# A change to a kernel

A Trainium2 kernel in raw Bass. Each change is traced through the code before it is run; then its result is given, and at the end why.

## The inputs

From the reference program:

~~~python
D_MODEL = 1024
BATCH = 1
SEQ = 1024
DEPTH = 1
CONV_CH = D_MODEL // 2
CONV_WIDTH = 31
N_HEADS = 8
HEAD_DIM = 64
ATTN_WIDTH = N_HEADS * HEAD_DIM
D_FF = ((8 * D_MODEL // 3 + 255) // 256) * 256
Q_BLOCK = 128
EPS = 1e-6
COL_SIZES = (2 * CONV_CH,
             ATTN_WIDTH,
             ATTN_WIDTH,
             ATTN_WIDTH,
             N_HEADS,
             D_MODEL,
             D_MODEL)
IN_COLS = sum(COL_SIZES)
COL_SPLITS = tuple(int(s) for s in np.cumsum(COL_SIZES)[:-1])
CTX_LEN = 256
GRID_W = 64
ATTN_HEADS = 4
ATTN_HEAD_DIM = 64
ATTN_V_DIM = 2 * ATTN_HEAD_DIM
ATTN_QK_W = ATTN_HEADS * 2 * ATTN_HEAD_DIM
ATTN_V_W = ATTN_HEADS * ATTN_V_DIM
CONV_W = 512
CONV_K = 3
MIX_W = ATTN_V_W + CONV_W
PROJ_W = 2 * ATTN_QK_W + ATTN_V_W + 3 * CONV_W
ROPE_BASE = 10000.0
ROT_AXIS = ATTN_HEAD_DIM // 2
N_EXPERTS = 16
CAP_FACTOR = 2
D_EXPERT = 1024
_drawn_inputs = setup_inputs
def setup_inputs(seed=0):
    out = dict(first_inputs(seed))
    for name, value in second_inputs(seed + 1).items():
        if name != "x":
            out[name + "_2"] = value
    return out
def setup_inputs(seed=0):
    import zlib
    import numpy as np
    out = dict(_drawn_inputs(seed))
    spreads = {}
    factors = {'g_conv_ln': 3.253,
     'b_conv_ln': 3.644,
     'g_q': 5.788,
     'g_k': 4.73,
     'norm_post_ffn_2': 4.774,
     'lambda_q1_2': 3.608,
     'lambda_q2_2': 8.0,
     'lambda_k2_2': 8.0,
     'subln_g_2': 5.965}
    for name, (base, spread) in spreads.items():
        noise = np.random.default_rng([zlib.crc32(name.encode()), seed]).standard_normal(out[name].shape)
        drawn = base * np.exp(spread * noise) if base else spread * noise
        out[name] = __import__('jax').numpy.asarray(drawn.astype(out[name].dtype))
    for name, factor in factors.items():
        out[name] = (out[name] * factor).astype(out[name].dtype)
    return out
~~~

## The kernel

This version passes the check below. Parts that the changes do not touch are left out, as marked.

~~~python
from contextlib import ExitStack
import numpy as np
import concourse.bass as bass
from concourse import mybir
ALU = mybir.AluOpType
ACT = mybir.ActivationFunctionType
F32 = mybir.dt.float32
F32R = mybir.dt.float32r
U32 = mybir.dt.uint32
AX = mybir.AxisListType
P = 128
S = 1024
D = 1024
NT = S // P
# ... lines 15 to 20 left out
MISC = 1720
HALVES = (slice(0, 512), slice(512, 1024))
SHARED = (
    (("cols_T", 2), ("pj_mm", 32)),
    (("n1_T", 16), ("cum_mm", 1), ("qk_T", 32), ("ga_mm", 16), ("gb_mm", 16), ("n2_T", 16), ("ffu_mm", 4),
     ("a2_qk1", 32), ("sl_mm", 1)),
    (("glu_mm", 16), ("fg_mm", 2), ("fg_T", 1), ("pj_half", 32)),
    (("at_pTa", 64), ("ada_mm", 12), ("a2_pv", 32), ("mc_T", 1), ("xm_T", 8), ("ex_mm", 192)),
    (("at_pv", 64), ("ya_mm", 16), ("res_k", 3), ("md_T", 1), ("cx_T", 8), ("kc_mm", 4), ("n3_T", 16),
     ("a2_qk0", 32)),
    (("at_oT", 32), ("ln_sum", 2), ("ln_var", 2), ("yc_mm", 16), ("res_mm", 52), ("vc_mm", 4), ("qk2_mm", 16),
     ("v2_mm", 16), ("cv2_mm", 24), ("a2_pT", 96), ("rt_mm", 8), ("aff_T", 4), ("top_T", 1), ("AB_mm", 1),
     ("xs_T", 32), ("last_up", 1)),
    (("at_pTd", 32), ("ffg_mm", 4), ("a2_oT", 32), ("o2_mm", 8), ("hi_T", 32)),
    (("round", 2), ("n1_sq", 8), ("pj_v", 32), ("a2_val", 32), ("hi_hi", 32)),
    (("w_hi", 143), ("a2_exp1", 32)),
    (("n1_hi", 16), ("glu_sig", 8), ("cf", 1), ("fgT", 2), ("fg_a", 2), ("pj_sq", 32), ("a2_sq", 32), ("xm_a", 8),
     ("aff_exp", 2), ("h7_a", 1), ("e_hi", 192)),
    (("qk_ev", 32), ("a2_p", 96), ("ys", 30), ("n5_sq", 8), ("last_sq", 1)),
    (("at_exp", 64), ("ga", 16), ("gb", 16), ("ms_hi", 8), ("res_sq", 40), ("n3_hi", 16), ("c2_u", 8),
     ("a2_exp0", 32)),
    (("at_pta", 64), ("cn_hi", 8), ("n2_hi", 16), ("ffg", 4), ("vc", 4), ("qk2", 16), ("v2", 16), ("sk_hi", 24),
     ("o_hi", 8), ("o2_sq", 8), ("ex_silu", 32)),
    (("at_ot", 32), ("ln_sq", 8), ("ln_root", 2), ("os_hi", 4), ("cn", 8), ("n2_hat_a", 1),
     ("xc_sq", 2), ("cx_hi", 8), ("kc", 4), ("n3_a", 8), ("lm_exp", 1), ("mc_hi", 4)),
    (("mx_hi", 32), ("n4_sq", 8), ("xst_hi", 32)),
    (("n1_ms", 8), ("pj_nrm", 32), ("mx_lo", 32), ("o2_norm", 8)),
# ... lines 48 to 54 stand in the diff
     ("c2_m", 8), ("a2_max1", 32), ("n4_hat", 14)),
    (("at_rec", 64), ("ms_lo", 8), ("res", 52), ("subg", 1), ("lm", 5), ("a2_mix", 32), ("o2", 8), ("aff0", 5),
     ("tk_ix", 16), ("gT", 1), ("e_lo", 188), ("n5_hat", 8)),
    (("at_om", 64), ("ln_mid", 8), ("ln_rec", 2), ("mg_z", 16), ("n2_ms", 2), ("row_one", 2), ("mdr", 1),
     ("xc_ms", 2), ("md", 3), ("cx_lo", 8), ("rp", 8), ("mod_row", 3), ("sk_lo", 24), ("o_lo", 8), ("o2_ms", 8)),
    (("at_ptd", 32), ("ln_mul", 8), ("os_lo", 4), ("cn_lo", 8), ("mg_y", 16), ("n2_hat", 2), ("ffm", 4),
     ("xc_hat", 2), ("cx", 8), ("c2_o", 8), ("mc_lo", 4), ("sl", 1), ("lgs", 8), ("aff7", 5), ("tk", 32), ("ixf", 1),
     ("AB", 1), ("pick", 5), ("iT", 1), ("xst", 32), ("last_sum", 2), ("last_ms", 1), ("last_hat", 1),
     ("last_row", 1)),
    (("consts", 6), ("n1_inv", 8), ("zero", 1), ("qk_ones", 4), ("pj_inv", 32), ("a2_om", 32), ("anti", 2),
     ("o2_inv", 8), ("last_inv", 1)),
    (("pj_aug", 32), ("n2_inv", 2), ("xc_inv", 2), ("n3_inv", 2), ("a2_po", 64), ("n4_inv", 8), ("h7_p", 2),
     ("e_lp", 4), ("n5_inv", 8)),
)
def program(nc, a, out):
    with ExitStack() as ctx:
        Kernel(nc, ctx, a, out).emit()
class Stream:
    def __init__(self, name, raw, size):
        self.name, self.raw, self.size = name, raw, size
        self.items, self.done, self.slot, self.before, self.landed = [], [], [], [], []
        self.per_raw, self.made_hi, self.made_lo = [0] * len(raw), 0, 0
    def add(self, pieces, done):
        r = len(self.items) % len(self.raw)
        self.per_raw[r] += 16 * len(pieces)
        self.landed.append(self.per_raw[r])
        self.items.append(pieces)
# ... lines 82 to 92 left out
class Kernel:
# ... lines 94 to 101 left out
    def sem(self, name, count=None):
        chain = self.chain.get(name, ((name, 0),))
        first = chain[0][0]
        if first not in self.sems:
            self.sems[first] = self.ctx.enter_context(self.nc.semaphore(first))
        if count is None:
            return self.sems[first]
        before = [n for n, _ in chain].index(name)
        return self.sems[first], sum(c for _, c in chain[:before]) + count
# ... lines 111 to 119 left out
    def f(self, kb, *shape):
        return self.view(F32, kb, shape)
# ... lines 122 to 131 left out
    def memory(self):
        nc, a, m, f = self.nc, self.a, self.m, self.f
        self.base = base = (nc.sbuf_base + 31) // 32 * 32
        self.misc = nc.alloc_sbuf_tensor_at("misc", [P, MISC], F32, offset=base + 201 * 1024)
        self.ident_r, self.mask_r = [nc.alloc_sbuf_tensor_at(f"round{j}", [P, P], F32R, offset=base + 201 * 1024 + j * P * 4)
                                     for j in (0, 3)]
        self.ident = self.ident_r[:, 0:P].bitcast(F32)
        self.ps = self.ctx.enter_context(nc.psum_tensor("ps", [P, 8, 512], F32))
        dram = lambda n, *shape: nc.dram_tensor(n, shape, F32, kind="Internal").ap()
        self.xh_dram, self.ff_dram = dram("xhat_scratch", S, D), dram("ff_scratch", S, D)
        self.x3_dram, self.mod_dram = dram("x3_scratch", S, D), dram("mod_scratch", 2, 6 * D)
        self.x1_dram, self.hid_dram = dram("x1_scratch", S, D), dram("hid_scratch", 7 * FF // 2, 512)
        self.ffo_dram = dram("ffo_scratch", FF // 2, 2048)
        self.rows_dram = dram("rows_scratch", 4, D)
        self.x_in = a["x"].rearrange("o s d -> (o s) d")
        self.out_rows = self.out.rearrange("o s d -> (o s) d")
        self.eye, self.ones, self.tri, self.mask, self.nhalf = m(P), m(P), m(P), m(P), m(64)
        self.colsA, self.colsB, self.bfb, self.gqk = m(56), m(124), m(8), m(2)
        self.ss3, self.ss, self.inv = m(8, 3), m(8), m(8)
        self.cf = m(8, 2)
        self.two_eyes = m(8)
        o = self.mpos
        self.row_parts = [self.misc[:, o + j * P:o + (j + 1) * P] for j in range(2)] + [self.tri, self.mask]
        self.zf, self.zb, self.lf = m(64), m(64), m(64)
        self.Lp, self.cc, self.ncc = m(8, 8), m(8, 8), m(8, 8)
        self.rows_a, self.rows_b, self.crow = f(104, P), f(104.5, P), f(105, P)
        self.where, row = {}, 0
        for name, n in (("g_mix", 8), ("g_ffn", 8), ("norm_pre_mix_2", 8), ("norm_pre_ffn_2", 8), ("b_dw", 4),
                        ("g_conv_ln", 4), ("b_conv_ln", 4), ("conv_w", 12)):
# ... lines 161 to 167 stand in the diff
        self.SQ = [f(86.0625 + j, 256) for j in range(2)]
        self.OM = [f(88.0625, P), m(P)]
        self.PB = [f(89 + 4 * j, 1024) for j in range(2)]
        self.PT = [f(97 + 4 * j, 8, P) for j in range(2)]
        self.OT = f(105, 4, 1024)
        self.st4, self.iv4 = [m(4), m(4)], [m(4), m(4)]
        self.nmax, self.rsum, self.rinv = [m(1), m(1)], [m(1), m(1)], [m(1), m(1)]
        self.GA, self.rs = f(64, 8, 1024), f(96, 1024)
        self.CNh = [self.r((100, 193, 197, 165)[ct], 1024) for ct in range(4)]
        self.CNl = [self.r(137 + 4 * ct, 1024) for ct in range(4)]
        self.OTh, self.OTl = self.r(121, 4, 1024), self.r(105, 4, 1024)
        self.sg = [f(96 + 2 * j, 512) for j in range(2)]
        self.X, self.MS = f(105, 8, 1024), self.pair(0, 32, 8, 1024)
        self.jk = [[f(145 + 2 * j, 512) for j in range(2)], 2 * [f(165, 512)]]
        self.H2 = self.pair(0, 32, 8, 1024)
        self.first_tiles = [f(o, 512) for o in (140, 142, 145, 147)]
        self.second_tiles = [f(o, 512) for o in (149, 151)]
        self.out_raw = [f(o, 2048) for o in (137, 145, 193)]
        self.bq = [[f(96 + 8 * k + 2 * j, 512) for j in range(4)] for k in range(4)]
        piece = lambda k, j: self.r(96 + 8 * k + 2 * j, 512)
        self.TT = {"T1": [self.pair(64 + 2 * k, 72 + 2 * k, 512) for k in range(4)],
                   "T2": [self.pair(80 + 2 * k, 88 + 2 * k, 512) for k in range(4)],
                   "T3": [(piece(k, 0), piece(k, 1)) for k in range(4)],
                   "T4": [(piece(k, 2), piece(k, 3)) for k in range(4)]}
        self.snap1, self.snap16, self.snap165 = f(128, 512), [f(130, 512), f(132, 512)], f(134, 512)
        self.S1 = [f(136, 512), f(138, 512)]
        self.fraw = [[f(32 + 4 * k + 2, 512) for k in range(4)], [f(4 * k + 2, 512) for k in range(4)]]
# ... lines 195 to 244 left out
    def col(self, name, i):
        return self.colsA[:, self.where[name] + i:self.where[name] + i + 1]
# ... lines 247 to 254 left out
        for mt in range(4):
# ... lines 256 to 265 left out
        for mt in range(8):
# ... lines 267 to 269 left out
        for mt in range(8):
# ... lines 271 to 293 left out
        for mt in range(4):
# ... lines 295 to 306 left out
        for ct in range(4):
# ... lines 308 to 426 left out
        sp, a, sem = self.sp, self.a, self.sem
# ... lines 428 to 444 left out
        pool, sem = self.pool, self.sem
# ... lines 446 to 471 left out
    def pool_sums_load(self, m, j):
        n = self.SUM_SETS[j].index(m)
        if n:
            self.pool.wait_ge(*self.sem(f"t_out{j}", 16 * n))
# ... lines 476 to 478 left out
    def pool_sums_make(self, m, j):
        pool, sem = self.pool, self.sem
# ... lines 481 to 489 left out
        pool.dma_start(self.ffo_dram[m * P:(m + 1) * P, :], self.out_raw[j]).then_inc(sem(f"t_out{j}"), 16)
# ... lines 491 to 502 left out
    def act_rows(self):
        act, a, sem = self.act, self.a, self.sem
        vec = lambda v: v.rearrange("o (c p) -> (o c) p", p=P)
        for name in ("g_mix", "g_ffn", "norm_pre_mix_2", "norm_pre_ffn_2", "b_dw", "g_conv_ln", "b_conv_ln"):
# ... lines 507 to 511 left out
    def act_front(self):
        act, sem = self.act, self.sem
# ... lines 514 to 519 left out
        def high(n):
            half, f = n // 8, n % 8
            act.wait_ge(*sem("n1_T", n + 1))
            act.activation(self.HT[0][:, f, HALVES[half]], self.ps[:, self.n1_bank(n), :], ACT.Copy,
                           scale=self.col("g_mix", f)).then_inc(sem("n1_hi"), 1)
# ... lines 525 to 531 left out
        act.wait_ge(*sem("cols", 1))
# ... lines 533 to 540 left out
    def dve_front(self):
        dve, sem, ps = self.dve, self.sem, self.ps
# ... lines 543 to 548 left out
        def low(n):
            half, f = n // 8, n % 8
            dve.wait_ge(*sem("n1_hi", n + 1))
            dve.scalar_tensor_tensor(
                out=self.HT[1][:, f, HALVES[half]], in0=ps[:, self.n1_bank(n), :], scalar=self.col("g_mix", f),
                in1=self.HT[0][:, f, HALVES[half]].bitcast(F32), op0=ALU.mult, op1=ALU.subtract).then_inc(
                sem("n1_lo"), 1)
# ... lines 556 to 558 left out
        dve.tensor_copy(self.colsA, ps[:, 7, 0:56]).then_inc(sem("cols"), 1)
        dve.wait_ge(*sem("cols", 1))
# ... lines 561 to 578 left out
    def pe_front(self):
        pe, sem, ps, ident = self.pe, self.sem, self.ps, self.ident
# ... lines 581 to 588 left out
        for i in range(4):
            pe.wait_ge(*sem("n1_hat", i + 1))
            if i == 0:
                pe.wait_ge(*sem("cols", 1))
# ... lines 593 to 598 left out
    def pe_turn_rest(self):
        pe, sem = self.pe, self.sem
        for f in range(8):
            if f >= 6:
                pe.wait_ge(*sem("n1_lo", f + 3))
# ... lines 604 to 608 left out
    def pe_glu(self):
        pe, sem = self.pe, self.sem
        for mt in range(4):
            for part in range(2):
                (w,) = self.operand(self.ws, 2 * mt + part)
                for hf in range(2):
                    n = 4 * mt + 2 * part + hf
                    if n == 7:
                        pe.wait_ge(*sem("cols", 3))
                    elif n < 8:
                        pe.wait_ge(*sem("n1_lo", (1, 9)[n] if n < 2 else 16))
                    elif part == 0:
                        pe.wait_ge(*sem("glu_sig", 2 * (mt - 2) + hf + 1))
                    else:
                        pe.wait_ge(*sem("glu", 2 * (mt - 2) + hf + 1))
                    for k in range(8):
                        if n < 2:
                            pe.wait_ge(*sem("n1_lo", 8 * n + k + 1))
# ... lines 627 to 633 left out
    def pe_turn_taps(self):
        pe, sem, ps, ident = self.pe, self.sem, self.ps, self.ident
        pe.wait_ge(*sem("n1_lo", 16))
# ... lines 637 to 639 left out
    def act_glu(self):
        for mt in range(4):
            self.high(self.ws, 2 * mt + 3)
            for hf in range(2):
                n = 4 * mt + hf
                self.act.wait_ge(*self.sem("glu_mm", n + 1))
                self.act.activation(self.CA[:, mt, HALVES[hf]], self.ps[:, n % 8, :], ACT.Sigmoid).then_inc(
                    self.sem("glu_sig"), 1)
            self.high(self.ws, 2 * mt + 4)
    def dve_glu(self):
        for mt in range(4):
            self.low(self.ws, 2 * mt + 4)
            if mt == 1:
                self.dve.wait_ge(*self.sem("cols_T", 2))
                self.dve.tensor_copy(self.colsB, self.ps[:, 7, 64:188]).then_inc(self.sem("cols"), 1)
                self.dve.tensor_copy(self.cf.rearrange("p k r -> p r k"),
                                     self.ps[:, 7, 192:208].rearrange("p (r k) -> p r k", r=2)).then_inc(
                    self.sem("cols"), 1)
            for hf in range(2):
                n = 4 * mt + 2 + hf
                c = self.CA[:, mt, HALVES[hf]]
                self.dve.wait_ge(*self.sem("glu_sig", 2 * mt + 2))
                self.dve.wait_ge(*self.sem("glu_mm", n + 1))
                self.dve.tensor_tensor(c, self.ps[:, n % 8, :], c, ALU.mult).then_inc(self.sem("glu"), 1)
    def pe_forget(self):
        pe, sem, ps = self.pe, self.sem, self.ps
# ... lines 666 to 673 left out
    def pe_turn_forget(self):
        pe, sem, ps = self.pe, self.sem, self.ps
        pe.wait_ge(*sem("glu", 5))
        pe.wait_ge(*sem("fgT", 2))
        pe.wait_ge(*sem("fg_two", 1))
# ... lines 679 to 681 left out
    def act_forget(self):
        act, sem = self.act, self.sem
        act.wait_ge(*sem("cols", 3))
# ... lines 685 to 688 left out
            act.copy(self.fgT[0:16, HALVES[hf]], self.ps[0:16, hf, :]).then_inc(sem("fgT"), 1)
        self.high(self.ws, self.i_pj + 6)
        act.wait_ge(*sem("fg_d", 3))
        act.activation(self.zb, self.zb, ACT.Exp, scale=-1.0).then_inc(sem("fg_a"), 1)
        act.wait_ge(*sem("fg_a", 1))
        act.activation(self.zb, self.zb, ACT.Ln, bias=1.0).then_inc(sem("fg_a"), 1)
    def dve_forget(self):
        dve, sem = self.dve, self.sem
        dve.wait_ge(*sem("round", 1))
        dve.tensor_tensor(self.two_eyes[0:16, :], self.ident[0:16, 0:8], self.ident[0:16, 8:16], ALU.add).then_inc(
            sem("fg_two"), 1)
        self.low(self.ws, self.i_pj + 6)
        dve.wait_ge(*sem("fg_T", 1))
        by8 = lambda x: x.rearrange("p (a b) -> p a b", a=8)
        dve.tensor_tensor(by8(self.zf), by8(self.ps[:, 2, 0:64]),
                          self.bfb.rearrange("p (o b) -> p o b", o=1).to_broadcast([P, 8, 8]), ALU.add).then_inc(
            sem("fg_d"), 1)
        dve.wait_ge(*sem("fg_d", 1))
        dve.tensor_scalar(self.zb, self.zf, -1.0, None, ALU.mult).then_inc(sem("fg_d"), 1)
        dve.wait_ge(*sem("fg_d", 2))
        dve.tensor_tensor(self.zb, self.zb, self.zf, ALU.max).then_inc(sem("fg_d"), 1)
        dve.wait_ge(*sem("fg_a", 2))
        dve.scalar_tensor_tensor(out=self.lf, in0=self.zf, scalar=0.0, in1=self.zb, op0=ALU.min,
                                 op1=ALU.subtract).then_inc(sem("fg_d"), 1)
        for i in range(1, 8):
            dve.wait_ge(*sem("fg_d", 3 + i))
            dve.tensor_tensor(self.Lp[:, i, :], self.Lp[:, i - 1, :], self.lf[:, (i - 1) * 8:i * 8],
# ... lines 716 to 723 stand in the diff
                dve.wait_ge(*sem("cols", 3))
                for j in range(2):
                    dve.wait_ge(*sem(f"t_out{j}", 64))
# ... lines 727 to 737 stand in the diff
            self.pool.memset(self.QK[j][:, 0:2, 64:65], 1.0).then_inc(self.sem("qk_ones"), 1)
            self.pool.memset(self.QK[j][:, 2:4, 65:66], 1.0).then_inc(self.sem("qk_ones"), 1)
    def pe_cumulate(self):
        pe, sem, ps = self.pe, self.sem, self.ps
        pe.wait_ge(*sem("fg_d", 11))
        pe.wait_ge(*sem("glu", 7))
        self.mm(ps[:, 6, 0:64], self.ones, self.Lp.rearrange("p a b -> p (a b)"), True, False)
        self.mm(ps[:, 6, 0:64], self.tri, self.lf, False, True).then_inc(sem("cum_mm"), 1)
    def dve_cumulate(self):
        dve, sem = self.dve, self.sem
        dve.wait_ge(*sem("cum_mm", 1))
        dve.tensor_copy(self.cc.rearrange("p a b -> p (a b)"), self.ps[:, 6, 0:64]).then_inc(sem("cc"), 1)
        dve.tensor_scalar(self.ncc.rearrange("p a b -> p (a b)"), self.ps[:, 6, 0:64], -1.0, None,
                          ALU.mult).then_inc(sem("cc"), 1)
    UNITS = [(i, h) for i in range(NT) for h in range(2)]
    def wide_before(self, g, u):
        return 8 * g + max(0, u - 8)
    def tile_bank(self, t):
        return (5, 7)[t % 2]
    def scores_of(self, u):
        b0, kw = 2 * (u % 2), (self.UNITS[u][0] + 1) * P
        return b0, self.ps[:, b0:b0 + 1 + (kw > 512), :].rearrange("p a b -> p (a b)")[:, 0:kw]
    def unit(self, s, back):
        n = s - 4 - back
        return (n // 16, n % 16) if 0 <= n < 64 else (None, None)
    def tile(self, s, back):
# ... lines 764 to 773 left out
            self.pe_dense(s, 0)
            g, u = self.unit(s, 0)
            if g is not None:
                self.pe_scores(g, u)
            if s == 0:
                self.pe_turn_forget()
            g, u = self.unit(s, 2)
            if g is not None:
                self.pe_values(g, u)
            g, u = self.unit(s, 1)
            if g is not None:
                self.pe_turn_p(g, u, 0)
            self.pe_dense(s, 1)
            if s == 1:
                self.pe_cumulate()
            if g is not None and u >= 8:
                self.pe_turn_p(g, u, 1)
    def pe_dense(self, s, part):
        quarter = 2 * (s % 2) + part
        if s < 64:
            self.pe_project(s // 16, s % 16 // 2, quarter)
        elif s < 70:
            self.pe_gate_tile((s - 64) // 2, quarter)
    def act_attention(self):
        for s in range(71):
            if s == 64:
                self.high(self.ws, self.i_ga + 2)
# ... lines 801 to 806 stand in the diff
            g, t = self.tile(s, 2)
            if g is not None:
                self.act_squares(g, t)
            g, t = self.tile(s, 3)
            if g is not None:
                self.act_turn_qk(g, t)
            g, u = self.unit(s, 3)
            if g is not None and u % 2:
                self.act_copy_o(g, u)
            g, u = self.unit(s, 0)
            if g is not None:
                self.act_exp(g, u)
            g, u = self.unit(s, 1)
            if g is not None:
                self.act_copy_p(g, u)
            g, t = self.tile(s, 2)
            if g is not None:
                self.act_values(g, t)
# ... lines 825 to 831 stand in the diff
                self.dve_cumulate()
            if s == 64:
                self.low(self.ws, self.i_ga + 2)
            elif s and s % 16 == 15:
                self.low(self.ws, min(self.i_pj + 6 * (s // 16 + 1) + 3, self.i_ga + 1))
            elif s and s % 16 == 0:
                self.low(self.ws, self.i_pj + 6 * (s // 16 + 1))
            tg, t = self.tile(s, 2)
            if tg is not None:
                self.dve_mean_squares(tg, t)
            g, u = self.unit(s, 0)
            if g is not None:
                self.dve_largest(g, u)
            g, u = self.unit(s, 1)
            if g is not None:
                self.dve_inverse_sum(g, u)
            g, u = self.unit(s, 2)
            if g is not None:
                self.dve_scale(g, u)
            if tg is not None:
                self.dve_normed(tg, t)
            taps = self.TAPS[s % 16] if 4 <= s < 64 else 2 * (s % 16 > 0)
            if taps == 3:
                self.dve_taps(1)
            g, u = self.unit(s, 1)
            if g is not None and u >= 8:
                self.dve_copy_p(g, u)
            self.dve_taps(min(taps, 2))
    def pe_project(self, g, t, quarter):
        pe, sem, ps = self.pe, self.sem, self.ps
# ... lines 862 to 866 left out
        elif quarter == 0:
            pe.wait_ge(*sem(("glu_sig", "glu")[t], 8))
# ... lines 869 to 877 left out
        act, sem = self.act, self.sem
# ... lines 879 to 891 left out
        dve, sem = self.dve, self.sem
# ... lines 893 to 899 left out
        dve.tensor_scalar(self.st4[j], self.st4[j], 1.0 / 64, EPS, ALU.mult, ALU.add).then_inc(sem("pj_ms"), 1)
    def dve_normed(self, g, t):
        dve, sem = self.dve, self.sem
        pq, pk, _ = self.segments(g, t)
        n, j = 8 * g + t, t % 2
        dve.wait_ge(*sem("pj_inv", n + 1))
        if n >= 2:
            dve.wait_ge(*sem("qk_T", n - 1))
        for q, src in ((0, pq), (1, pk)):
            m = dve.tensor_tensor(
                self.QK[j][:, 2 * q:2 * q + 2, 0:64], src.rearrange("p (h d) -> p h d", h=2),
                self.iv4[j][:, 2 * q:2 * q + 2].rearrange("p (h o) -> p h o", o=1).to_broadcast([P, 2, 64]), ALU.mult)
        m.then_inc(sem("pj_nrm"), 1)
    def pool_project(self):
        pool, sem = self.pool, self.sem
        for n in range(4 * NT):
            g, t = n // NT, n % NT
            j = t % 2
            pool.wait_ge(*sem("pj_ms", n + 1))
            if n >= 2:
                pool.wait_ge(*sem("pj_nrm", n - 1))
            pool.tensor_tensor(self.iv4[j], self.st4[j], self.nhalf[:, 0:4], ALU.pow).then_inc(sem("pj_inv"), 1)
            if n == 0:
                pool.wait_ge(*sem("cc", 2))
                pool.wait_ge(*sem("qk_ones", 4))
            if n >= 2:
                pool.wait_ge(*sem("qk_T", n - 1))
# ... lines 927 to 932 stand in the diff
        pe.wait_ge(*sem("pj_aug", 8 * g + t + 1))
        pe.wait_ge(*sem("pj_nrm", 8 * g + t + 1))
        for q in range(4):
            m = pe.transpose(ps[0:66, self.tile_bank(t), q * P:(q + 1) * P], self.QK[t % 2][:, q, :], self.ident)
        m.then_inc(sem("qk_T"), 1)
    def act_turn_qk(self, g, t):
        act, sem = self.act, self.sem
        v = self.ps[0:66, self.tile_bank(t), :].rearrange("p (q n) -> p q n", q=4)
        sl = slice(t * P, (t + 1) * P)
        act.wait_ge(*sem("qk_T", 8 * g + t + 1))
        if g:
            act.wait_ge(*sem("at_qk", 16 * g))
        act.activation(self.QT[0:66, :, sl], v[:, 0:2, :], ACT.Copy, scale=self.gqk[0:66, 0:1])
        act.activation(self.KT[0:66, :, sl], v[:, 2:4, :], ACT.Copy, scale=self.gqk[0:66, 1:2]).then_inc(
            sem("qk_ev"), 1)
    def pe_scores(self, g, u):
        pe, sem = self.pe, self.sem
        i, h = self.UNITS[u]
        kw = (i + 1) * P
        b0, _ = self.scores_of(u)
        pe.wait_ge(*sem("qk_ev", 8 * g + i + 1))
        if g or u >= 2:
            pe.wait_ge(*sem("at_exp", 16 * g + u - 1))
        else:
            pe.wait_ge(*sem("fg_d", 1))
            pe.wait_ge(*sem("glu", 6))
        for c0 in range(0, kw, 512):
# ... lines 960 to 967 left out
        dve, sem = self.dve, self.sem
# ... lines 969 to 974 left out
        act, sem = self.act, self.sem
# ... lines 976 to 984 left out
        pe, sem, ps = self.pe, self.sem, self.ps
# ... lines 986 to 1000 left out
        act, sem = self.act, self.sem
# ... lines 1002 to 1007 left out
        dve, sem, j = self.dve, self.sem, u % 2
# ... lines 1009 to 1014 left out
        dve, sem, j = self.dve, self.sem, u % 2
# ... lines 1016 to 1020 left out
        pe, sem = self.pe, self.sem
# ... lines 1022 to 1035 left out
        dve, sem = self.dve, self.sem
# ... lines 1037 to 1044 left out
        pe, sem = self.pe, self.sem
# ... lines 1046 to 1051 left out
        act, sem, i = self.act, self.sem, self.UNITS[u][0]
# ... lines 1053 to 1060 left out
        pe, sem = self.pe, self.sem
        mt, hf = n // 2, n % 2
# ... lines 1063 to 1077 left out
        mt, hf = n // 2, n % 2
# ... lines 1079 to 1082 left out
    def pe_gate_a(self):
        pe, sem, ps = self.pe, self.sem, self.ps
        for mt in range(8):
# ... lines 1086 to 1089 left out
            if mt == 3:
                pe.wait_ge(*sem("ln_add", 3))
# ... lines 1092 to 1094 left out
                for hf in range(2):
                    self.mm(ps[:, 4 + hf, :], self.ones, self.CA[:, 0, HALVES[hf]], True, True).then_inc(sem("ln_sum"), 1)
            if mt == 5:
                pe.wait_ge(*sem("ln_add", 6))
                for hf in range(2):
                    self.mm(ps[:, 4 + hf, :], self.ones, self.CA[:, 0, HALVES[hf]], True, True).then_inc(sem("ln_var"), 1)
    def act_gate_a(self):
        act, sem, ps = self.act, self.sem, self.ps
        act.wait_ge(*sem("at_pv", 64))
        for mt in range(8):
# ... lines 1105 to 1108 left out
            if mt == 3:
                for n in range(8):
                    hf, ct = n // 4, n % 4
                    act.wait_ge(*sem("ln_mid", n + 1))
                    act.activation(self.CA[:, ct, HALVES[hf]], self.CO[:, ct, HALVES[hf]], ACT.Square).then_inc(
                        sem("ln_sq"), 1)
            if mt == 5:
                for hf in range(2):
                    r = self.rs[:, HALVES[hf]]
                    act.wait_ge(*sem("ln_ms", hf + 1))
                    act.activation(r, r, ACT.Sqrt).then_inc(sem("ln_root"), 1)
            if mt == 6:
                self.act_normed()
    def act_normed(self):
        act, sem = self.act, self.sem
        act.wait_ge(*sem("at_ot", 32))
        act.wait_ge(*sem("ln_var", 2))
        for c in range(4):
            act.activation(self.OTh[:, c, :], self.OT[:, c, :], ACT.Copy).then_inc(sem("os_hi"), 1)
        for n in range(8):
            hf, ct = n // 4, n % 4
            v = self.CO[:, ct, HALVES[hf]]
            act.wait_ge(*sem("ln_mul", n + 1))
            act.activation(v, v, ACT.Silu, bias=self.col("b_conv_ln", ct), scale=self.col("g_conv_ln", ct)).then_inc(
                sem("cn"), 1)
            act.wait_ge(*sem("cn", n + 1))
            act.activation(self.CNh[ct][:, HALVES[hf]], v, ACT.Copy).then_inc(sem("cn_hi"), 1)
    def dve_gate_a(self):
# ... lines 1137 to 1145 stand in the diff
                dve.wait_ge(*sem("ln_add", 2))
                dve.tensor_tensor(self.CA[:, 0, :], self.CA[:, 0, :], self.CA[:, 1, :], ALU.add).then_inc(sem("ln_add"), 1)
                for n in range(8):
                    hf, ct = n // 4, n % 4
                    v = self.CO[:, ct, HALVES[hf]]
                    dve.wait_ge(*sem("ln_sum", hf + 1))
                    dve.scalar_tensor_tensor(out=v, in0=ps[:, 4 + hf, :], scalar=-1.0 / 512, in1=v, op0=ALU.mult,
                                             op1=ALU.add).then_inc(sem("ln_mid"), 1)
            if mt == 4:
                dve.wait_ge(*sem("ln_sq", 8))
                for c in (0, 2):
                    dve.tensor_tensor(self.CA[:, c, :], self.CA[:, c, :], self.CA[:, c + 1, :], ALU.add).then_inc(
                        sem("ln_add"), 1)
                dve.wait_ge(*sem("ln_add", 5))
                dve.tensor_tensor(self.CA[:, 0, :], self.CA[:, 0, :], self.CA[:, 2, :], ALU.add).then_inc(sem("ln_add"), 1)
            if mt == 5:
                for hf in range(2):
                    r = self.rs[:, HALVES[hf]]
                    dve.wait_ge(*sem("ln_var", hf + 1))
                    if hf == 0:
                        dve.wait_ge(*sem("at_pv", 64))
                    dve.tensor_scalar(r, ps[:, 4 + hf, :], 1.0 / 512, EPS, ALU.mult, ALU.add).then_inc(sem("ln_ms"), 1)
                    dve.wait_ge(*sem("ln_root", hf + 1))
                    dve.reciprocal(r, r).then_inc(sem("ln_rec"), 1)
                    dve.wait_ge(*sem("ln_rec", hf + 1))
                    for ct in range(4):
                        v = self.CO[:, ct, HALVES[hf]]
                        dve.tensor_tensor(v, v, r, ALU.mult).then_inc(sem("ln_mul"), 1)
            if mt == 6:
# ... lines 1175 to 1178 left out
                for n in range(8):
                    hf, ct = n // 4, n % 4
                    dve.wait_ge(*sem("cn_hi", n + 1))
                    dve.tensor_tensor(self.CNl[ct][:, HALVES[hf]], self.CO[:, ct, HALVES[hf]],
                                      self.CNh[ct][:, HALVES[hf]].bitcast(F32), ALU.subtract).then_inc(sem("cn_lo"), 1)
    def pe_merge(self):
        pe, sem, ps = self.pe, self.sem, self.ps
        for mt in range(8):
# ... lines 1187 to 1196 left out
            wc, wa = self.operand(self.ws, self.i_mg + 2 * mt + 1)
            for hf in range(2):
# ... lines 1199 to 1202 left out
                else:
                    pe.wait_ge(*sem("ln_ms", 2))
                for k in range(4):
                    t = self.mm3(ps[:, 4 + hf, :], (wc[0][:, k], wc[1][:, k]),
# ... lines 1207 to 1219 left out
        act, sem = self.act, self.sem
        for mt in range(8):
# ... lines 1222 to 1232 left out
        dve, sem, ps = self.dve, self.sem, self.ps
        dve.wait_ge(*sem("ga", 16))
        for mt in range(8):
# ... lines 1236 to 1272 left out
    def act_square(self, last, b, i, c0, cols):
# ... lines 1274 to 1277 left out
        self.act.activation(self.jk[last][i % 2][:, 0:cols], self.X[:, i, c0:c0 + cols], ACT.Square,
# ... lines 1279 to 1314 left out
        pe, sem, base = self.pe, self.sem, self.out_base(s)
# ... lines 1316 to 1339 left out
        pe, sem, base = self.pe, self.sem, self.out_base(s)
# ... lines 1341 to 1372 left out
        pe, sem = self.pe, self.sem
# ... lines 1374 to 1391 left out
        pe, sem = self.pe, self.sem
# ... lines 1393 to 1397 left out
    def act_n2_high(self, n):
        self.act.wait_ge(*self.sem("n2_T", n + 1))
        self.act.activation(self.H2[0][:, n % 8, HALVES[n // 8]], self.ps[:, self.n2_bank(n), :], ACT.Copy,
                            scale=self.col("g_ffn", n % 8)).then_inc(self.sem("n2_hi"), 1)
    def act_norm2(self, i):
        act, sem = self.act, self.sem
# ... lines 1404 to 1427 left out
    def dve_n2_low(self, n):
# ... lines 1429 to 1432 left out
        self.dve.scalar_tensor_tensor(
            out=self.H2[1][:, f, HALVES[half]], in0=self.ps[:, self.n2_bank(n), :], scalar=self.col("g_ffn", f),
# ... lines 1435 to 1498 left out
        before = q - (2 if half else 4)
# ... lines 1500 to 1509 left out
        sp, sem = self.sp, self.sem
# ... lines 1511 to 1518 left out
        dve, sem = self.dve, self.sem
# ... lines 1520 to 1537 left out
        pe, sem = self.pe, self.sem
# ... lines 1539 to 1547 left out
        dve, sem = self.dve, self.sem
# ... lines 1549 to 1559 left out
        pool, sem = self.pool, self.sem
# ... lines 1561 to 1566 left out
        pool, sem = self.pool, self.sem
# ... lines 1568 to 1570 left out
    def act_right_whole(self, n):
        act, sem = self.act, self.sem
# ... lines 1573 to 1579 left out
        act.activation(self.bq[n % 4][1 + (n >= 12)], self.ps[:, self.n2_bank(n), :], ACT.Copy,
                       scale=self.col("g_ffn", n % 8)).then_inc(sem("bt"), 1)
    def dve_right_sums(self, k):
        dve, sem = self.dve, self.sem
# ... lines 1584 to 1598 left out
        act, sem = self.act, self.sem
# ... lines 1600 to 1605 left out
        dve, sem = self.dve, self.sem
# ... lines 1607 to 1611 left out
        sp, sem = self.sp, self.sem
# ... lines 1613 to 1624 left out
        pool, sem = self.pool, self.sem
# ... lines 1626 to 1633 left out
        dve, sem = self.dve, self.sem
# ... lines 1635 to 1641 left out
        act, sem = self.act, self.sem
# ... lines 1643 to 1654 left out
        dve, sem = self.dve, self.sem
# ... lines 1656 to 1663 left out
        pe, sem, ps = self.pe, self.sem, self.ps
# ... lines 1665 to 1690 left out
        dve, sem = self.dve, self.sem
# ... lines 1692 to 1698 left out
        pe, sem = self.pe, self.sem
# ... lines 1700 to 1735 left out
        act, sem = self.act, self.sem
# ... lines 1737 to 1762 left out
        dve, sem = self.dve, self.sem
# ... lines 1764 to 1790 left out
        dve, sem = self.dve, self.sem
# ... lines 1792 to 1811 left out
    def pool_keep(self, m, names):
        places = dict(zip(("A11", "A12", "S1", "A22"), self.hidden_pair(m)))
        places.update(S2=places["A11"], S3=places["A22"], S4=places["A12"])
        for name in names:
            if name[0] == "S":
# ... lines 1817 to 1823 left out
        pool, sem = self.pool, self.sem
# ... lines 1825 to 1902 left out
        pool, sem = self.pool, self.sem
# ... lines 1904 to 1956 left out
    def sp_down(self):
        sp, sem = self.sp, self.sem
# ... lines 1959 to 1961 left out
        for j in range(3):
            sp.wait_ge(*sem(f"t_out{j}", 16 * len(self.SUM_SETS[j])))
# ... lines 1964 to 1981 left out
        act, sem = self.act, self.sem
# ... lines 1983 to 1994 left out
        dve, sem = self.dve, self.sem
# ... lines 1996 to 1999 left out
        pe, sem = self.pe, self.sem
# ... lines 2001 to 2008 left out
        pe, sem = self.pe, self.sem
# ... lines 2010 to 2096 left out
        pool, sem = self.pool, self.sem
# ... lines 2098 to 2122 left out
        dve, sem = self.dve, self.sem
# ... lines 2124 to 2134 left out
        dve, sem, modT = self.dve, self.sem, self.modT
# ... lines 2136 to 2159 left out
        pe, sem = self.pe, self.sem
# ... lines 2161 to 2173 left out
        dve, sem = self.dve, self.sem
# ... lines 2175 to 2187 left out
        pe, sem, ps = self.pe, self.sem, self.ps
        XC = self.XC
        for mt in range(4):
# ... lines 2191 to 2199 left out
        pe, sem, XC = self.pe, self.sem, self.XC
# ... lines 2201 to 2212 left out
        act, sem, ps = self.act, self.sem, self.ps
        for mt in range(4):
# ... lines 2215 to 2225 left out
        pe, sem = self.pe, self.sem
# ... lines 2227 to 2241 left out
        act, sem = self.act, self.sem
# ... lines 2243 to 2266 left out
        dve, sem = self.dve, self.sem
# ... lines 2268 to 2295 left out
        pool, sem = self.pool, self.sem
# ... lines 2297 to 2306 left out
        pool, sem = self.pool, self.sem
# ... lines 2308 to 2316 left out
        dve, sem = self.dve, self.sem
        dve.wait_ge(*sem("places", 48))
        dve.tensor_reduce(self.turn_sign, self.rot, AX.X, ALU.add, negate=True).then_inc(sem("rp_sign"), 1)
# ... lines 2320 to 2322 left out
        dve, sem = self.dve, self.sem
# ... lines 2324 to 2335 left out
        pe, sem, ps = self.pe, self.sem, self.ps
# ... lines 2337 to 2369 left out
        act, sem, ps = self.act, self.sem, self.ps
# ... lines 2371 to 2402 left out
        dve, sem = self.dve, self.sem
# ... lines 2404 to 2465 left out
        pe, sem, ps = self.pe, self.sem, self.ps
        for ct in range(4):
# ... lines 2468 to 2492 left out
        act, sem = self.act, self.sem
# ... lines 2494 to 2496 left out
        for ct in range(4):
# ... lines 2498 to 2506 left out
    def dve_conv2(self):
        dve, sem, ps, u = self.dve, self.sem, self.ps, self.u2
        self.dve_stack(0, ("Q0", "K0", "C0", "Q1"))
        for ct in range(4):
# ... lines 2511 to 2523 left out
            tap = lambda j: self.col("conv_w", j * 4 + ct)
            dve.wait_ge(*sem("c2_m", 2 * ct + 2))
            dve.tensor_scalar(o, u, tap(1), None, ALU.mult).then_inc(sem("c2_tap"), 1)
            dve.wait_ge(*sem("c2_tap", 3 * ct + 1))
            dve.scalar_tensor_tensor(out=o[:, 1:], in0=u[:, 0:S - 1], scalar=tap(0), in1=o[:, 1:], op0=ALU.mult,
                                     op1=ALU.add).then_inc(sem("c2_tap"), 1)
            dve.wait_ge(*sem("c2_tap", 3 * ct + 2))
            dve.scalar_tensor_tensor(out=o[:, 0:S - 1], in0=u[:, 1:], scalar=tap(2), in1=o[:, 0:S - 1], op0=ALU.mult,
# ... lines 2532 to 2542 left out
        pool, a, sem = self.pool, self.a, self.sem
# ... lines 2544 to 2559 left out
        dve, sem, lam, c, t = self.dve, self.sem, self.lams, self.lamc, self.lt
# ... lines 2561 to 2593 left out
        pe, sem = self.pe, self.sem
# ... lines 2595 to 2610 left out
        pe, sem, ps = self.pe, self.sem, self.ps
# ... lines 2612 to 2660 left out
        act, sem, ps = self.act, self.sem, self.ps
# ... lines 2662 to 2736 left out
        dve, sem = self.dve, self.sem
# ... lines 2738 to 2743 left out
        dve, sem, ps = self.dve, self.sem, self.ps
# ... lines 2745 to 2790 left out
        pool, sem = self.pool, self.sem
# ... lines 2792 to 2807 left out
        sp, sem = self.sp, self.sem
# ... lines 2809 to 2819 left out
        pool, sem = self.pool, self.sem
# ... lines 2821 to 2862 left out
        pe, sem = self.pe, self.sem
# ... lines 2864 to 2871 left out
        pe, sem = self.pe, self.sem
# ... lines 2873 to 2898 left out
        act, sem = self.act, self.sem
# ... lines 2900 to 2921 left out
        dve, sem = self.dve, self.sem
# ... lines 2923 to 2959 left out
        dve, sem, x = self.dve, self.sem, self.scr4[i % 3]
# ... lines 2961 to 2974 left out
        pe, sem = self.pe, self.sem
# ... lines 2976 to 2983 left out
        dve, sem = self.dve, self.sem
# ... lines 2985 to 2993 left out
        dve, sem = self.dve, self.sem
# ... lines 2995 to 3003 left out
        dve, sem, n = self.dve, self.sem, a1 - a0
# ... lines 3005 to 3019 left out
        pe, sem = self.pe, self.sem
# ... lines 3021 to 3032 left out
        act, sem = self.act, self.sem
# ... lines 3034 to 3038 left out
        dve, sem = self.dve, self.sem
# ... lines 3040 to 3047 left out
        pe, sem = self.pe, self.sem
# ... lines 3049 to 3061 left out
        pe, sem, ps = self.pe, self.sem, self.ps
# ... lines 3063 to 3077 left out
        act, sem = self.act, self.sem
# ... lines 3079 to 3086 left out
        dve, sem, ps = self.dve, self.sem, self.ps
# ... lines 3088 to 3126 left out
        sp, sem = self.sp, self.sem
# ... lines 3128 to 3156 left out
    def pool_experts(self):
        pool, sem = self.pool, self.sem
# ... lines 3159 to 3166 left out
        for e in range(NE - 1):
# ... lines 3168 to 3170 left out
            pool.indirect_dma_start(
                self.ff_dram, bass.IndirectOffsetOnAxis(ap=self.iT[:, e:e + 1], axis=0), self.YS, None,
                bounds_check=S - 1, compute_op=ALU.add).then_inc(sem("scat"), 16)
# ... lines 3174 to 3179 left out
        for dst, rows, name in ((self.XS, self.ff_dram, "dma_lf"), (self.last_x, self.out_rows, "dma_lx")):
            pool.indirect_dma_start(
                dst, None, rows, bass.IndirectOffsetOnAxis(ap=self.iT[:, NE - 1:NE], axis=0),
                bounds_check=S - 1).then_inc(sem(name), 16)
    def tokens_of(self, e):
        return (self.YS, "xs1", 16) if e == 1 else (self.XS, "xs0", 16 * max(e, 1))
    def pool_gather(self, e):
        dst, name, _ = self.tokens_of(e)
        self.pool.indirect_dma_start(
            dst, None, self.xh_dram, bass.IndirectOffsetOnAxis(ap=self.iT[:, e:e + 1], axis=0),
            bounds_check=S - 1).then_inc(self.sem(name), 16)
# ... lines 3191 to 3391 left out
    def pool_out(self):
# ... lines 3393 to 3407 left out
        pool.indirect_dma_start(
            self.out_rows, bass.IndirectOffsetOnAxis(ap=self.iT[:, NE - 1:NE], axis=0), self.XS,
            None, bounds_check=S - 1).then_inc(sem("dma_last"), 16)
# ... lines 3411 to 3464 left out
        self.pe_ffn()
        self.pe_context_keys()
        self.pe_norm3()
        self.pe_qkv2()
        self.pe_conv2()
        self.pe_attention2()
        self.pe_wout2()
        self.pe_router()
        self.pe_experts()
    def scalar_program(self):
        self.act_rows()
        self.act_front()
        self.act_glu()
        self.act_forget()
        self.act_attention()
        self.act_gate_a()
        self.act_merge()
        self.act_wout()
        self.act_ffn()
        self.act_context_keys()
        self.act_norm3()
        self.act_qkv2()
        self.act_conv2()
        self.act_attention2()
        self.act_wout2()
        self.act_router()
        self.act_first_parts()
# ... lines 3492 to 3498 stand in the diff
        self.dve_attention()
        self.dve_gate_a()
        self.dve_merge()
        self.dve_wout()
        self.dve_ffn()
        self.dve_norm3()
        self.dve_qkv2()
        self.dve_conv2()
        self.dve_attention2()
        self.dve_wout2()
        self.dve_router()
        self.dve_experts()
        self.dve_out()
    def pool_program(self):
        self.pool_front()
        self.pool_ones()
        self.pool_project()
        self.pool_residual()
        self.pool_norm2()
        self.pool_ffn()
        self.pool_load_mod()
        self.pool_norm3()
        self.pool_rope()
        self.pool_lambda()
        self.pool_conv2()
        self.pool_attention2()
        self.pool_wout2()
# ... lines 3526 to 3540 left out
_INS = ["x", "g_mix", "w_in", "b_forget", "w_dw", "b_dw", "g_conv_ln", "b_conv_ln", "w_conv_out", "g_q", "g_k",
# ... lines 3542 to 3560 left out
def kernel(**inputs):
# ... lines 3562 to 3571 left out
    o = nc.dram_tensor("out_0_dram", (1, S, D), F32, kind="ExternalOutput").ap()
# ... lines 3573 to 3575 left out
~~~

## The check

Each version is built for the chip and then run in the instruction-level simulator with its race detector on. The run must end, and the outputs must be finite and agree with the reference within bounds. A version can fail by a data race, a semaphore race, a deadlock, NaN or inf, wrong values, a read of memory that it has not written, or a refusal by the build. The simulator fills memory that was never written with NaN and refuses most reads of bytes that still belong to an earlier tile.

## Change 1, to the kernel above

~~~diff
--- before.py
+++ after.py
@@ -48,7 +48,7 @@
     (("cols", 3), ("cc", 2), ("pj_st", 32)),
     (("n1_hat", 8), ("pj_ms", 32)),
     (("w_lo", 143), ("a2_fac", 96), ("n4_ms", 8), ("hid", 32), ("out_dve", 4)),
-    (("n1_lo", 16), ("glu", 8), ("fg_two", 1), ("fg_d", 11), ("taps", 124), ("ln_add", 6), ("ln_ms", 2),
+    (("n1_lo", 16), ("glu", 8), ("fg_two", 1), ("fg_d", 11), ("taps", 93), ("ln_add", 6), ("ln_ms", 2),
      ("mg_add", 16), ("n2_ss", 2), ("ada", 16), ("n3_ss", 2), ("n3_lo", 16), ("rp_sign", 2), ("rp_sin", 8),
      ("c2_tap", 12), ("a2_max0", 32), ("wrm", 3), ("xm_d", 8), ("hi_lo", 32), ("n5_ms", 8)),
     (("at_max", 64), ("n2_lo", 16), ("asum", 128), ("n3_ms", 2), ("n3_hat", 2), ("n3_d", 8), ("rp_cos", 8),
@@ -161,7 +161,7 @@
             self.where[name] = row
             row += n
         self.HT = self.pair(0, 32, 8, 1024)
-        self.CA, self.CO = f(121, 4, 1024), f(137, 4, 1024)
+        self.CA, self.CO, self.tap = f(121, 4, 1024), f(137, 4, 1024), f(193, 1024)
         self.fgT = f(105, 1024)
         self.QT, self.KT, self.VV = f(64, 2, 1024), f(72, 2, 1024), [f(80, 8, P), f(165, 8, P)]
         self.QK = [f(84 + 1.03125 * j, 4, 66) for j in range(2)]
@@ -716,8 +716,8 @@
                               ALU.add).then_inc(sem("fg_d"), 1)
     def dve_taps(self, n):
         dve, sem = self.dve, self.sem
-        for k in range(self.taps, min(self.taps + n, 124)):
-            tap, ct = k // 4, k % 4
+        for k in range(self.taps, min(self.taps + n, 93)):
+            tap, ct = k // 3, k % 3
             wc = self.colsB[:, (30 - tap) * 4 + ct:(30 - tap) * 4 + ct + 1]
             if tap == 0:
                 dve.wait_ge(*sem("glu", 8))
@@ -727,11 +727,29 @@
                 dve.tensor_scalar(self.CO[:, ct, :], self.CA[:, ct, :], wc, self.col("b_dw", ct), ALU.mult,
                                   ALU.add).then_inc(sem("taps"), 1)
             else:
-                dve.wait_ge(*sem("taps", k - 3))
+                dve.wait_ge(*sem("taps", k - 2))
                 dve.scalar_tensor_tensor(out=self.CO[:, ct, tap:], in0=self.CA[:, ct, 0:S - tap], scalar=wc,
                                          in1=self.CO[:, ct, tap:], op0=ALU.mult, op1=ALU.add).then_inc(
                     sem("taps"), 1)
-        self.taps = min(self.taps + n, 124)
+        self.taps = min(self.taps + n, 93)
+    def pool_taps(self, n):
+        pool, sem = self.pool, self.sem
+        c = self.CO[:, 3, :]
+        for k in range(self.taps_pool, min(self.taps_pool + n, 31)):
+            wc = self.colsB[:, (30 - k) * 4 + 3:(30 - k) * 4 + 4]
+            if k == 0:
+                pool.wait_ge(*sem("glu", 8))
+                pool.wait_ge(*sem("cols", 3))
+                for j in range(3):
+                    pool.wait_ge(*sem(f"t_out{j}", (64, 64, 48)[j]))
+                pool.tensor_scalar(c, self.CA[:, 3, :], wc, self.col("b_dw", 3), ALU.mult, ALU.add).then_inc(
+                    sem("taps_p"), 1)
+            else:
+                pool.wait_ge(*sem("taps_p", k))
+                pool.tensor_scalar(self.tap[:, k:], self.CA[:, 3, 0:S - k], wc, None, ALU.mult).then_inc(sem("tap_p"), 1)
+                pool.wait_ge(*sem("tap_p", k))
+                pool.tensor_tensor(c[:, k:], c[:, k:], self.tap[:, k:], ALU.add).then_inc(sem("taps_p"), 1)
+        self.taps_pool = min(self.taps_pool + n, 31)
     def pool_ones(self):
         self.pool.wait_ge(*self.sem("n1_T", 16))
         for j in range(2):
@@ -801,6 +819,7 @@
             elif s and s % 16 == 15:
                 if s == 63:
                     self.act.wait_ge(*self.sem("t_out2", 48))
+                    self.act.wait_ge(*self.sem("taps_p", 31))
                 self.high(self.ws, min(self.i_pj + 6 * (s // 16 + 1) + 3, self.i_ga + 1))
             elif s and s % 16 == 0:
                 self.high(self.ws, self.i_pj + 6 * (s // 16 + 1))
@@ -825,7 +844,7 @@
             if s in (67, 69):
                 self.act_gate_tile((s - 67) // 2)
         self.act_gate_tile(2)
-    TAPS = (3, 3, 2, 3, 1, 1, 1, 1, 1, 1, 1, 1, 2, 3, 1, 1)
+    TAPS = (2, 2, 2, 2, 1, 1, 1, 1, 1, 1, 1, 1, 2, 2, 1, 1)
     def dve_attention(self):
         for s in range(71):
             if s == 2:
@@ -927,6 +946,7 @@
             heads = lambda x: x[:, t, 2 * g:2 * g + 2].rearrange("p (h o) -> p h o", o=1)
             pool.tensor_copy(self.QK[j][:, 0:2, 65:66], heads(self.cc))
             pool.tensor_copy(self.QK[j][:, 2:4, 64:65], heads(self.ncc)).then_inc(sem("pj_aug"), 1)
+            self.pool_taps(1)
     def pe_turn_qk(self, g, t):
         pe, sem, ps = self.pe, self.sem, self.ps
         pe.wait_ge(*sem("pj_v", 8 * g + t + 1))
@@ -1137,9 +1157,10 @@
         dve, sem, ps = self.dve, self.sem, self.ps
         for mt in range(8):
             self.low(self.ws, self.i_ga + mt + 3)
-            self.dve_taps(4 if mt < 2 else 124)
+            self.dve_taps(4 if mt < 2 else 93)
             if mt == 3:
-                dve.wait_ge(*sem("taps", 124))
+                dve.wait_ge(*sem("taps", 93))
+                dve.wait_ge(*sem("taps_p", 31))
                 for c in range(2):
                     dve.tensor_tensor(self.CA[:, c, :], self.CO[:, 2 * c, :], self.CO[:, 2 * c + 1, :], ALU.add).then_inc(
                         sem("ln_add"), 1)
@@ -3492,7 +3513,7 @@
         self.act_experts()
         self.act_out()
     def vector_program(self):
-        self.taps = 0
+        self.taps, self.taps_pool = 0, 0
         self.dve_front()
         self.dve_glu()
         self.dve_forget()
~~~

### Trace

1. Hunks in order.
   - SHARED: the "taps" entry goes from 124 to 93, inside the chain "n1_lo, glu, fg_two, fg_d, taps, ln_add, ...".
   - memory: `self.tap = f(193, 1024)`, 4 KiB at KiB 193 to 197.
   - dve_taps: three channel tiles, `tap, ct = k // 3, k % 3`, wait `k - 2`, limit 93.
   - New pool_taps for channel tile 3, with new names "taps_p" and "tap_p".
   - act_attention, s == 63: a wait for taps_p 31.
   - TAPS: new tuple.
   - pool_project: `self.pool_taps(1)` after each pj_aug.
   - dve_gate_a: limit 93, waits for taps 93 and taps_p 31.
   - vector_program: `self.taps, self.taps_pool = 0, 0`.

2. Chain counts. `sem` returns the sum of the earlier entries plus the count, so each entry must equal the real number of increments. DVE makes 3 tiles times 31 taps = 93 increments, one in each branch. The ln_add base becomes 16+8+1+11+93 = 129, and 129 increments precede the first ln_add. All the printed members of that chain down to ln_add are DVE increments, and `wait_ge(*sem("taps", 93))` still stands before the first ln_add. The chain is consistent.

3. DVE loop.
   - k=0,1,2: tap 0 on tiles 0,1,2, tensor_scalar.
   - k=3: tap 1, ct 0, waits for count 1, which is k=0 finished, the same CO tile.
   - k=46: tap 15, ct 1, waits for 44, meaning k=43 finished (tap 14, ct 1).
   - k=92: tap 30, ct 2, waits for 90, so k=89 finished.
   The distance in k is 3 and the count is one more than the index, so k-2 is exact. The column `(30 - tap) * 4 + ct` keeps stride 4, which is right because colsB still holds four tiles.

4. Are 93 taps issued? Steps 1 to 3 give 6. Steps 4 to 63 give 4*22 - 8 = 80, for 86 in all. Steps 65 to 70 add two each and reach the cap at 93. In any case `self.dve_taps(4 if mt < 2 else 93)` empties the rest before mt == 3. The `taps == 3` branch no longer fires, harmlessly.

5. Pool loop. pool_project runs n = 0..31 and calls pool_taps(1) each time, so tap k goes with n=k and the last, k=30, with n=30; n=31 adds nothing.
   - k=0: writes CO[3], taps_p = 1.
   - k=1: waits taps_p 1, writes tap[1:], tap_p = 1, waits tap_p 1, adds into c[1:], taps_p = 2.
   - k=15: waits taps_p 15, and tap_p reaches 15.
   - k=30: waits 30, final taps_p = 31, tap_p = 30.
   The overwrite of tap at k waits for the add of k-1, which read it. The Trainium skill's GPSIMD engine page says consecutive Pool instructions are no barrier between cores; here every dependent pair has a completion wait as well.

6. Operands. `tensor_scalar` takes two [P,1] fp32 scalars from colsB and colsA, in SBUF; c, CA and tap are SBUF fp32. No PSUM operand reaches Pool. The in-place add has identical source and destination addresses. Slices `tap[:, k:]` and `CA[:, 3, 0:S - k]` both have 1024-k elements. Column (30-k)*4+3 runs from 123 down to 3, inside 124.

7. Is the data Pool reads there? CA[3] is complete at glu 8 (mt = 3, both halves). colsB is covered by cols 3, and colsA was copied under cols 1 before that on the same semaphore. Both waits stand at k == 0.

8. Old users of the bytes. CO spans 137 to 153, so CO[3] is 149 to 153, inside out_raw[1] (145 to 153) and over second_tiles at 149 and 151. tap at 193 to 197 is inside out_raw[2] (193 to 201). Pool waits for t_out 64, 64, 48, which closes all three outgoing DMAs. Could those waits block for ever? Those DMAs are Pool's own. DVE's first tap already waits for t_out0 and t_out1 at 64, before dve_cumulate gives cc 2, which Pool needs at n=0. Thus at least those two come before. For t_out2, the call site is left out, but pool_project holds no such call. A later call would have its tile, `out_raw[2]`, at 193 to 201, and ACT's existing wait for t_out2 48 at s == 63 makes one unlikely.

9. New users of 193 to 197. CNh[1] at 193 is written in act_normed, after ln_mul, itself after ln_add and therefore after taps_p 31. ACT at s == 63 already waited for t_out2 48 before `high`, evidence that weight halves enter this region there; the added wait for taps_p 31 orders them after tap's last read. The stream's slot lines are left out, so an earlier use cannot be excluded by print.

10. Does the ACT wait at s == 63 deadlock? Pool at n=30 needs pj_ms 31, pj_nrm 29, qk_T 29. PE finishes projecting tile 30 in steps 60 and 61. `tile(s, 2)` is left out in body. Scores for unit 60 come at s = 64 and need qk_ev 31, so the natural reading is tile 30 at s=62 for squares and mean squares, s=63 for the turn. ACT squares at 62 are therefore issued before the s=63 wait. DVE's dve_mean_squares at 62 stands before its own s=63 work. pj_nrm 29 and qk_T 29 belong to tile 28, steps 58 and 59. Nothing Pool needs lies behind ACT's wait. Had tile 30's squares fallen at s=63, after `high`, this would hang; the parity of the pipeline speaks against it.

11. Does pool_taps delay a producer in a circle? Inside it Pool waits only on its own two semaphores after k=0, so pj_inv comes later in time but always comes.

12. Readers and overwriters of CO[3] and CA[3]. The first reader of CO[3] outside Pool is the DVE add for c=1 at mt == 3, after `taps_p` 31. CA[0], CA[1] are written there, CA[3] only by ACT squares after ln_mid. Both follow the wait. OTh at 121 comes later still.

13. taps_pool is set in vector_program and read while pool_program is emitted. The program definitions run scalar, vector, pool; the registration lines are left out. If Pool were traced first, the attribute would be missing. Two more semaphores are also opened, since neither new name is in SHARED; the total against the limit cannot be formed.

14. Values. The channel 3 sum takes the same taps in the same order, with multiply and add in two fp32 instructions; only rounding could differ.

15. Weighing. No printed line gives a fault. The riskiest new access is the tap buffer at 193, closed before by `pool.wait_ge` on t_out2 48 and after by `self.act.wait_ge(*self.sem("taps_p", 31))`. What remains is unseen: the tile parity, the emission order, the semaphore total and the stream slots. The forecast is a pass.

Verdict before the run: it passes the check (chance of passing: 80 in 100).

### Result

The version passed the check. It also gave the right result on a Trainium2 chip.

## Why change 1 passed

A near version failed with a semaphore race:

~~~text
SemaphoreRace: DVE (I-20697) waits for semaphore $108 n1_lo >= 39, which can be met by Pool (I-25876) (incremented it to 39) and also by DVE (I-20691) (incremented it to 40), DVE (I-20693) (incremented it to 41), DVE (I-20695) (incremented it to 42): on hardware the wait may pass after either.
~~~

From that version to this one:

~~~diff
--- before.py
+++ after.py
@@ -49,5 +49,5 @@
     (("n1_hat", 8), ("pj_ms", 32)),
     (("w_lo", 143), ("a2_fac", 96), ("n4_ms", 8), ("hid", 32), ("out_dve", 4)),
-    (("n1_lo", 16), ("glu", 8), ("fg_two", 1), ("fg_d", 11), ("taps", 93), ("taps_p", 31), ("ln_add", 6), ("ln_ms", 2),
+    (("n1_lo", 16), ("glu", 8), ("fg_two", 1), ("fg_d", 11), ("taps", 93), ("ln_add", 6), ("ln_ms", 2),
      ("mg_add", 16), ("n2_ss", 2), ("ada", 16), ("n3_ss", 2), ("n3_lo", 16), ("rp_sign", 2), ("rp_sin", 8),
      ("c2_tap", 12), ("a2_max0", 32), ("wrm", 3), ("xm_d", 8), ("hi_lo", 32), ("n5_ms", 8)),
~~~

The risky point is the counting of one hardware semaphore by position. `sem` returns the chain's first semaphore and the sum of earlier entries plus the count. Before "taps" stand 16 + 8 + 1 + 11 = 36, so DVE's `dve.wait_ge(*sem("taps", k - 2))` at k = 5 asks for 39. That means three DVE taps only if every increment by another engine is ordered after those taps or after the wait.

In the near version ("taps_p", 31) sat in the same chain. Pool's first tap runs beside DVE's, so its increment mixed with theirs. The message shows it: Pool brought $108 to 39 and DVE brought it to 40, 41 and 42. The numbers fit k = 0 and 1 (37, 38) at s = 1, then Pool's k = 0, then DVE's k = 2, 3, 4, with k = 5 waiting; this mapping is likely, as the message gives only instruction ids. The wait no longer proves that k = 2, the previous write of `CO[:, 2, :]`, has finished.

Here "taps_p" is absent from `SHARED`, so `self.chain.get(name, ((name, 0),))` gives it a semaphore of its own. Pool's and DVE's counts separate, and the base of "ln_add" is 36 + 93 = 129, where the near version had 160. `dve.wait_ge(*sem("taps_p", 31))` then joins the two streams before CO[3] is read. The rule comes from the code and the message.

The trace in hindsight. The forecast was right. Step 2 decided it: 36 before "taps", 129 before "ln_add", and printed members down to "ln_add" incremented by DVE alone. Step 13 adds that neither new name is in `SHARED`; the trace never spelled out what sharing would do. Steps 8, 9, 10 and 13 rested partly on left-out lines: the outgoing sums' call sites, the weight stream's slots, the body of `tile`, the emission order and the semaphore total. The simulator pass and the chip's right result settle that this build has the attribute, enough semaphores and no hang at s == 63; the simulator's race detector reported nothing on the bytes at 193.

To carry over. When part of a counted loop moves to another engine in a kernel that chains several counts on one semaphore, check that the new engine's increments are either on a separate semaphore or, for each wait, counted by it, ordered after it, or ordered after the increments it counts.
